# A change to a kernel

A Trainium2 kernel in Tile. Each change is traced through the code before it is run; then its result is given, and at the end why.

## The inputs

From the reference program:

~~~python
D_MODEL = 1024
BATCH = 1
SEQ = 2048
DEPTH = 1
CHUNK = 64
D_MIX = D_MODEL
N_MIXERS = 4
GROUP_W = D_MIX // N_MIXERS
S5_CH = 16
S5_G = GROUP_W // S5_CH
S5_P = 64
RW_HD = 64
RW_H = GROUP_W // RW_HD
RW_W_LORA = 64
RW_A_LORA = 64
RW_G_LORA = 128
RW_IN = 3 * GROUP_W + RW_W_LORA + RW_A_LORA + RW_G_LORA
RW_GN_EPS = 64e-5
SB_HD = 64
SB_H = GROUP_W // SB_HD
SB_QBLOCK = 128
ML_HD = 64
ML_H = GROUP_W // ML_HD
ML_CONV = 4
D_FF = 2816
FFN_CONV = 3
LN_EPS = 1e-5
DN_ALPHA = (2 * DEPTH) ** 0.25
DN_BETA = (8 * DEPTH) ** -0.25
IN_SIZES = (GROUP_W, RW_IN, GROUP_W, GROUP_W, GROUP_W, GROUP_W, GROUP_W, GROUP_W, GROUP_W, ML_H, ML_H)
N_IN = sum(IN_SIZES)
RW_SIZES = (GROUP_W, GROUP_W, GROUP_W, RW_W_LORA, RW_A_LORA, RW_G_LORA)
kernel_name = 'hybrid_s5_rwkv7_stickbreak_mlstm_convffn'
_first_inputs = setup_inputs
_narrow_inputs = setup_inputs
~~~

The reference program's inputs, by name, type and shape:

~~~text
x: float32 [1, 2048, 1024]
ln_in_g: float32 [1024]
ln_in_b: float32 [1024]
w_in: float32 [1, 1024, 3080]
s5_lambda_re: float32 [1, 16, 64]
s5_lambda_im: float32 [1, 16, 64]
s5_log_dt: float32 [1, 16]
s5_b_re: float32 [1, 16, 64, 16]
s5_b_im: float32 [1, 16, 64, 16]
s5_c_re: float32 [1, 16, 16, 64]
s5_c_im: float32 [1, 16, 16, 64]
s5_d: float32 [1, 256]
s5_w_glu: float32 [1, 256, 256]
s5_b_glu: float32 [1, 256]
rw_mu: float32 [1, 1024]
rw_w0: float32 [1, 256]
rw_w2: float32 [1, 64, 256]
rw_a0: float32 [1, 256]
rw_a2: float32 [1, 64, 256]
rw_g2: float32 [1, 128, 256]
rw_k_k: float32 [1, 256]
rw_k_a: float32 [1, 256]
rw_r_k: float32 [1, 4, 64]
rw_ln_g: float32 [1, 256]
rw_ln_b: float32 [1, 256]
ml_conv_w: float32 [1, 4, 512]
ml_conv_b: float32 [1, 512]
ml_b_i: float32 [1, 4]
ml_b_f: float32 [1, 4]
ml_ln_g: float32 [1, 256]
w_out: float32 [1, 1024, 1024]
ln1_g: float32 [1, 1024]
ln1_b: float32 [1, 1024]
ffn_w_up: float32 [1, 1024, 5632]
ffn_conv_w: float32 [1, 3, 2816]
ffn_conv_b: float32 [1, 2816]
ffn_w_down: float32 [1, 2816, 1024]
ln2_g: float32 [1, 1024]
ln2_b: float32 [1, 1024]
~~~

## The kernel

This version passes the check below. Parts that the changes do not touch are left out, as marked.

~~~python
import math
from contextlib import ExitStack, nullcontext
import concourse.bass as bass
import concourse.tile as tile
from concourse import mybir
from concourse.masks import make_identity
from concourse._compat import with_exitstack
F32 = mybir.dt.float32
F32R = mybir.dt.float32r
AF = mybir.ActivationFunctionType
ALU = mybir.AluOpType
AX = mybir.AxisListType
PSUM = bass.MemoryType.PSUM
# ... lines 14 to 16 left out
TB = 512
# ... lines 18 to 32 left out
def r32(ap):
    return ap.bitcast(F32)
class K:
    def __init__(self, ctx, tc, a, seq):
# ... lines 37 to 40 left out
        self.const = ctx.enter_context(tc.tile_pool(name="const", bufs=1))
        self.dram = ctx.enter_context(tc.tile_pool(name="dram", bufs=1, space=DRAM))
        self.ps = ctx.enter_context(tc.tile_pool(name="ps", bufs=1, space=PSUM))
# ... lines 44 to 47 left out
    def load_ffn_conv(self):
        nc, a = self.nc, self.a
        self.ffn_cw = self.const.tile([128, NFF, 3], F32, name="ffn_cw")
        for j in range(3):
            FCQ(nc).dma_start(self.ffn_cw[:, :, j], a["ffn_conv_w"][0, j].rearrange("(f p) -> p f", p=128))
        self.ffn_cb = self.const.tile([128, NFF], F32, name="ffn_cb")
        FCQ(nc).dma_start(self.ffn_cb, a["ffn_conv_b"][0].rearrange("(f p) -> p f", p=128))
    def psum(self, tag, bufs, name=None, shape=None):
        if tag == "mm":
            self.mmi += 1
            tag, bufs = f"m{self.mmi % self.mmn}", 1
        return self.ps.tile(shape or [128, 512], F32, tag=tag, bufs=bufs, name=name or tag)
    def rsqrt(self, pool, out, var, eps):
# ... lines 61 to 63 left out
        nc.gpsimd.tensor_scalar(t, var, eps, None, op0=ALU.add)
        nc.gpsimd.tensor_tensor(out, t, self.mhalf.to_broadcast([128, n]), op=ALU.pow)
    def layer_norm(self, pool, out, src, g, b, tmp, e1=None, e2=None):
        nc = self.nc
        st = pool.tile([128, 2, 6], F32, tag="ln_st", name="ln_st")
# ... lines 69 to 78 left out
        (e2 or nc.gpsimd).tensor_tensor(out, tmp, b, op=ALU.add)
# ... lines 80 to 83 left out
    def split(self, hi, lo, src, eng="act"):
        nc = self.nc
        if eng == "act":
            nc.scalar.copy(hi, src)
        else:
            nc.vector.tensor_copy(hi, src)
        nc.vector.tensor_tensor(lo, src, r32(hi), op=ALU.subtract)
    def transposed_split(self, src_tiles, hi, lo, tag="a", ks=range(KD)):
        nc = self.nc
        for k in ks:
            p = self.psum(tag, 2, name="tp_ps")
            for t, s in enumerate(src_tiles):
                nc.tensor.transpose(p[:, t * 128:(t + 1) * 128], s[:, k * 128:(k + 1) * 128], self.ident)
            self.split(hi[:, k, :], lo[:, k, :], p)
def load_w(K_, pool, src, c0, n, tag, bufs, rows=D, eng="act", dma=None,
# ... lines 99 to 104 left out
    for o in range(0, n, step):
        for k in range(0, kt, ks):
            cs, kk = slice(o, o + step), slice(k, k + ks)
            raw = (rawpool or pool).tile([128, ks, step], F32, tag=rtag or tag + "r", bufs=rbufs or bufs, name="wraw")
            (dma or nc.sync).dma_start(raw, src.rearrange("(k p) n -> p k n", p=128)[:, kk, c0 + o:c0 + o + step])
            if eng == "act":
                nc.scalar.copy(hi[:, kk, cs], raw)
            else:
                (nc.gpsimd if eng == "pool" else nc.vector).tensor_copy(hi[:, kk, cs], raw)
            (lo_eng or nc.vector).tensor_tensor(lo[:, kk, cs], raw, r32(hi[:, kk, cs]), op=ALU.subtract)
    return hi, lo
def mm3(nc, ps, pairs, start=True, **kw):
    n = len(pairs)
    for i, (lh, ll, rh, rl) in enumerate(pairs):
        nc.tensor.matmul(ps, lh, rh, start=start and i == 0, stop=False, **kw)
        nc.tensor.matmul(ps, lh, rl, start=False, stop=False, **kw)
        nc.tensor.matmul(ps, ll, rh, start=False, stop=i == n - 1, **kw)
def load_wo(K_, st):
    c = st.enter_context(K_.tc.tile_pool(name="oc", bufs=1, reuse_waits="tile", side="right"))
    ws = [load_w(K_, c, K_.a["w_out"][0], i * 512, 512, f"wo{i}", 1, rtag="y", rbufs=3, piece=128)
          for i in range(2)]
    def load_y(ti):
        y = c.tile([128, KD, 128], F32R, tag="y", bufs=3, name="y")
        K_.nc.sync.dma_start(r32(y), K_.yT_d.rearrange("(k p) t -> p k t", p=128)[:, :, ti * 128:ti * 128 + 128])
        yh = c.tile([128, KD, 128], F32R, tag="yh", bufs=2, name="yh")
        K_.split(yh, y, r32(y))
        return y, yh
    return ws, load_y, load_y(0)
def phase_o(K_, wo):
    tc, nc, a = K_.tc, K_.nc, K_.a
    ws, load_y, ny = wo
    nt = 4 * K_.ntb
    with tc.tile_pool(name="ow", bufs=2, reuse_waits="tile") as w:
        def load(ti):
            h = w.tile([128, D], F32, tag="h", bufs=4, name="h")
            nc.sync.dma_start(h, a["x"][0, ti * 128:ti * 128 + 128, :])
            return h
# ... lines 142 to 160 stand in the diff
            G(T[7], r[:, 1], r[:, 0], op=ALU.subtract)
            G(T[4], q[:, 1], T[6], op=ALU.subtract)
            for i, t in ((5, T[5]), (7, T[7]), (3, r[:, 1]), (6, T[6]), (4, T[4])):
                put(i, t)
        nxt, last = load(0), None
        gi = K_.bcast_row(w, a["ln_in_g"], D, "ln_in_g", OBQ)
        bi = K_.bcast_row(w, a["ln_in_b"], D, "ln_in_b", OBQ)
        nc.scalar.mul(gi, gi, ALPHA)
        nc.scalar.mul(bi, bi, ALPHA)
        for ti in range(nt):
            t0 = ti * 128
            y, yh = ny
            h, nxt = nxt, load(ti + 1) if ti + 1 < nt else None
            if ti + 1 < nt:
                ny = load_y(ti + 1)
            if ti == 0:
                g = K_.bcast_row(w, a["ln1_g"][0], D, "ln1_g", OBQ)
                b = K_.bcast_row(w, a["ln1_b"][0], D, "ln1_b", OBQ)
            nc.scalar.activation(h, h, AF.Identity, scale=K_.lnst[:, ti, 1:2], bias=K_.lnst[:, ti, 0:1])
            nc.gpsimd.tensor_tensor(h, h, gi, op=ALU.mult)
            nc.vector.tensor_tensor(h, h, bi, op=ALU.add)
            for d in range(2):
                p = K_.psum("mm", 3)
                mm3(nc, p, [(yh[:, k, :], y[:, k, :], ws[d][0][:, k, :], ws[d][1][:, k, :]) for k in range(KD)])
                ds = slice(d * 512, (d + 1) * 512)
                nc.vector.tensor_tensor(h[:, ds], h[:, ds], p, op=ALU.add)
            if last:
                channels(*last)
            K_.layer_norm(w, h, h, g, b, h, e2=OE2(nc, ti))
            nc.sync.dma_start(K_.h1_d[t0:t0 + 128, :], h)
            last = (ti, h)
        channels(*last)
def proj_cm(K_, wt, hT, ps):
    mm3(K_.nc, ps, [(wt[0][:, k, :], wt[1][:, k, :], hT[k][0], hT[k][1]) for k in range(KD)])
def proj_tm(K_, wt, hT, ps, i):
    ts = slice(i * 128, (i + 1) * 128)
    mm3(K_.nc, ps, [(hT[k][0][:, ts], hT[k][1][:, ts], wt[0][:, k, :], wt[1][:, k, :]) for k in range(KD)])
def mlstm_conv(K_, w, ps, halo, wts, bias):
# ... lines 199 to 202 left out
    nc.scalar.activation(cv, ps, AF.Identity, bias=bias, scale=wts[:, h:h + 1])
    for d in range(h - 1, -1, -1):
        o, wd = h - d, wts[:, d:d + 1]
        STT(cv[:, o:], ps[:, 0:TB - o], wd, cv[:, o:], op0=ALU.mult, op1=ALU.add)
        STT(cv[:, 0:o], halo[:, d:], wd, cv[:, 0:o], op0=ALU.mult, op1=ALU.add)
    nc.vector.tensor_copy(halo, ps[:, TB - h:])
    return cv
def phase_p(K_, st, st5):
# ... lines 211 to 213 left out
    c = st.enter_context(tc.tile_pool(name="pc", bufs=1, reuse_waits="tile", side="right"))
    w = st.enter_context(tc.tile_pool(name="pw", bufs=2, reuse_waits="tile", side="right"))
    if True:
# ... lines 217 to 220 left out
        def layer_in(tb):
            xs = []
            for i in range(4):
                ti = tb * 4 + i
                x = w.tile([128, D], F32, tag="x", bufs=4, name="x")
                nc.sync.dma_start(x, a["x"][0, ti * 128:ti * 128 + 128, :])
# ... lines 227 to 231 left out
                rs, nm = K_.lnst[:, ti, 1:2], K_.lnst[:, ti, 0:1]
                K_.rsqrt(w, rs, mv[:, 1:2], LN_EPS)
                STT(nm, mv[:, 0:1], -1.0, rs, op0=ALU.mult, op1=ALU.mult)
                TS(x, x, mv[:, 0:1], rs, op0=ALU.subtract, op1=ALU.mult)
# ... lines 236 to 238 left out
            for k in range(KD):
# ... lines 240 to 243 left out
                TS(u, p, g[:, k:k + 1], b[:, k:k + 1], op0=ALU.mult, op1=ALU.add)
                nc.scalar.copy(hi[:, k, :], u)
                last = (nc.gpsimd if k % 2 else nc.vector).tensor_tensor(lo[:, k, :], u, r32(hi[:, k, :]),
                                                                         op=ALU.subtract)
            K_.hold = last.ins
            nc.sync.dma_start(K_.hT_d[tb, 0], r32(hi))
            nc.sync.dma_start(K_.hT_d[tb, 1], r32(lo))
# ... lines 251 to 256 left out
        TS(omu, mu, -1.0, 1.0, op0=ALU.mult, op1=ALU.add)
# ... lines 258 to 262 left out
        EV = lambda bufs=4, dt=F32: w.tile([128, TB], dt, tag="ev", bufs=bufs, name="ev")
        for tb in range(K_.ntb):
            tcs = slice(tb * TB, (tb + 1) * TB)
            def cm(c0):
                wt = load_w(K_, w, w_in, c0, 128, "wc", PWB, rawpool=w, rtag="raw", rbufs=PRB, lo_eng=nc.gpsimd, dma=PWQ(nc))
# ... lines 268 to 270 left out
            def mixed(s):
# ... lines 272 to 274 left out
                STT(t[:, 1:], p[:, 0:TB - 1], mu[:, s:s + 1], t[:, 1:], op0=ALU.mult, op1=ALU.add)
                STT(t[:, 0:1], rhalo[:, s:s + 1], mu[:, s:s + 1], t[:, 0:1], op0=ALU.mult, op1=ALU.add)
                nc.vector.tensor_copy(rhalo[:, s:s + 1], p[:, TB - 1:])
                return t
            for hf in range(2):
                p = cm(OFF_S5 + hf * 128)
                zp = EV()
                nc.scalar.copy(zp.rearrange("p (j n) -> p j n", j=S5J), p.rearrange("p (n j) -> p j n", j=S5J))
# ... lines 283 to 285 left out
            for hp in range(2):
                ps_ = slice(hp * 128, (hp + 1) * 128)
                for q, (rows, bias) in enumerate(((slice(0, 64), w0), (slice(64, 128), a0))):
# ... lines 289 to 293 left out
            if tb == 0:
                K_.s5 = s5_setup(K_, st5.enter_context(tc.tile_pool(name="5c", bufs=1, reuse_waits="tile")))
# ... lines 296 to 304 left out
            yield
def phase_q(K_, st):
# ... lines 307 to 309 left out
    c = st.enter_context(tc.tile_pool(name="qc", bufs=1, reuse_waits="tile", side="right"))
    w = st.enter_context(tc.tile_pool(name="qw", bufs=2, reuse_waits="tile", side="right"))
# ... lines 312 to 322 left out
    EV = lambda bufs=3, dt=F32: w.tile([128, TB], dt, tag="ev", bufs=bufs, name="ev")
    for tb in range(K_.ntb):
        tcs = slice(tb * TB, (tb + 1) * TB)
        hT = []
        for q in range(4):
            hq = [w.tile([128, 2, TB], F32R, tag=f"hT{i}", bufs=4, name=f"hT{i}") for i in range(2)]
            for i in range(2):
                HTQ(nc).dma_start(r32(hq[i]), K_.hT_d[tb, i][:, 2 * q:2 * q + 2, :])
            hT += [(hq[0][:, k, :], hq[1][:, k, :]) for k in range(2)]
        def cm(c0):
            wt = load_w(K_, w, w_in, c0, 128, "wc", 2, rawpool=w, rtag="raw", rbufs=QRB, kpiece=4, eng=QENG, lo_eng=nc.gpsimd)
# ... lines 334 to 336 left out
        for i in range(4):
# ... lines 338 to 342 left out
            yield
        for i in range(2):
# ... lines 345 to 347 left out
            yield
# ... lines 349 to 353 left out
        yield
        for c0, dst in ((OFF_MLV, K_.xv_d), (OFF_SBV, K_.sv_d)):
            for hf in range(2):
                t = EV()
                nc.scalar.copy(t, cm(c0 + hf * 128))
# ... lines 359 to 363 left out
                nc.scalar.copy(v[:, :, 0:64], p.rearrange("p (n d) -> p n d", d=64))
# ... lines 365 to 368 left out
                yield
        for q, off in enumerate((OFF_SBK, OFF_SBQ)):
            for hp in range(2):
                p = cm(off + hp * 128)
                kh, kl = EV(dt=F32R), EV(dt=F32R)
                if q:
                    nc.scalar.mul(kh, p, 0.125)
                    STT(kl, p, 0.125, r32(kh), op0=ALU.mult, op1=ALU.subtract)
                else:
                    K_.split(kh, kl, p)
                nc.sync.dma_start(K_.sk_d[q, 0, hp, :, tcs], r32(kh))
                nc.sync.dma_start(K_.sk_d[q, 1, hp, :, tcs], r32(kl))
                yield
def phase_s(K_, st):
    tc, nc, a = K_.tc, K_.nc, K_.a
    nkb = K_.seq // 128
    c = st.enter_context(tc.tile_pool(name="sc", bufs=1, reuse_waits="tile"))
    w = st.enter_context(tc.tile_pool(name="sw", bufs=2, reuse_waits="tile"))
# ... lines 387 to 401 left out
    def scores(u, q):
        n, i = u["n"], u["i"]
        ns, lg = slice(TB - n, TB), K_.psum("a", 2)
# ... lines 405 to 407 left out
        nc.tensor.matmul(lgn, q[1], kt, start=False, stop=not u["first"])
        if u["first"]:
# ... lines 410 to 415 left out
        back = slice(TB, TB - n - 1 if n < TB else None, -1)
        p = u["prev"]
        nc.vector.tensor_tensor_scan(af[:, back], r[:, back], zero.to_broadcast([128, n + 1]),
                                     p["af"][:, TB - p["n"]:TB - p["n"] + 1] if p else 1.0, op0=ALU.mult, op1=ALU.add)
        (nc.gpsimd if i % 4 in WPP else nc.vector).tensor_tensor(be[:, ns], be[:, ns], af[:, TB - n + 1:], op=ALU.mult)
        u.update(be=be, af=af)
    def flip(u):
# ... lines 423 to 427 left out
        if i % 4 in EVA:
            nc.scalar.copy(wt[:, 0:n], p[:, 0:n])
# ... lines 430 to 432 left out
    def values(u):
        nonlocal last
# ... lines 435 to 439 left out
        with tc.issue_after(last) if last is not None else nullcontext():
            for j in range(nb):
                kb = u["k0"] // 128 + j
                m = nc.tensor.matmul(o, v[:, kb, h * 64:h * 64 + 64], u["wt"][:, j * 128:(j + 1) * 128],
                                     start=u["first"] and j == 0, stop=u["k0"] == 0 and j == nb - 1,
                                     skip_group_check=True)
        last = m.ins
        if u["k0"] == 0 and e == 1 and u["t"] % 4 == 3:
            y = w.tile([128, TB], F32, tag="y", name="y")
            nc.scalar.copy(y, g["av"])
            nc.sync.dma_start(K_.yT_d[512 + g["hp"] * 128:512 + g["hp"] * 128 + 128, g["cs"]], y)
    def step(i):
        if 0 <= i - TLAG < len(units):
            flip(units[i - TLAG])
        j = i - TLAG - VLAG
        if 0 <= j < len(units) and j % 2:
            for e in range(2):
                values(units[j - 1 + e])
    units = []
    for tb in range(K_.ntb):
        cs = slice(tb * TB, (tb + 1) * TB)
        sk = lambda q, y: K_.sk_d[q, y].rearrange("a (e p) t -> p (a e) t", p=64)[:, :, cs]
        dh, dl = (w.tile([128, 4, TB], F32R, tag=n, bufs=1, name=n) for n in ("qdh", "qdl"))
        for y in range(2):
            o = slice(y * 64, y * 64 + 64)
            nc.sync.dma_start(r32(kst[o, :, cs]), sk(0, y))
            nc.sync.dma_start(r32(dh[o]), sk(1, 0))
            nc.sync.dma_start(r32(dl[o]), sk(1, 1))
        nc.sync.dma_start(v[:, tb * 4:tb * 4 + 4, :], K_.sv_d.rearrange("(b p) n -> p b n", p=128)[:, tb * 4:tb * 4 + 4, :])
        for hp in range(2):
            g = dict(hp=hp, cs=cs)
            for t in range(tb * 4, tb * 4 + 4):
                prev = [None, None]
                for kc in range(tb, -1, -1):
                    for e in range(2):
                        h, first = hp * 2 + e, kc == tb
                        u = dict(g=g, t=t, e=e, h=h, k0=kc * TB, n=(t % 4 + 1) * 128 if first else TB, first=first,
                                 i=len(units), prev=prev[e])
                        prev[e] = u
                        units.append(u)
                        qs = slice(t % 4 * 128, t % 4 * 128 + 128)
                        scores(u, (dh[:, h, qs], dl[:, h, qs]))
                        step(u["i"])
                        yield u["n"] / TB
    n = len(units)
    for i in range(n, n + TLAG + VLAG):
        step(i)
        yield 1
def head_norm_tm(K_, w, h, nh, eps, tag, sq=None):
# ... lines 489 to 491 left out
    nc.vector.tensor_reduce(mu, h, axis=AX.X, op=ALU.add)
    nc.vector.tensor_scalar(mu, mu, 1.0 / 64, None, op0=ALU.mult)
    yield
    nc.vector.tensor_tensor(h, h, bc(mu), op=ALU.subtract)
# ... lines 496 to 505 left out
def phase_x(K_, st):
    tc, nc, a = K_.tc, K_.nc, K_.a
    L, NCH = 128, TB // 128
    c = st.enter_context(tc.tile_pool(name="xc", bufs=1, reuse_waits="tile", side="right"))
    w = st.enter_context(tc.tile_pool(name="xw", bufs=2, reuse_waits="tile", side="right"))
# ... lines 511 to 541 left out
    for tb in range(K_.ntb):
        cs = slice(tb * TB, (tb + 1) * TB)
# ... lines 544 to 567 left out
    def loads(tb):
        cs = slice(tb * TB, (tb + 1) * TB)
# ... lines 570 to 597 left out
    def store(tb, hn, hp):
        cs = slice(tb * TB, (tb + 1) * TB)
# ... lines 600 to 609 left out
    for tb in range(K_.ntb):
# ... lines 611 to 639 left out
        for c0 in range(0, NCH, 2):
            pc = K_.psum("mm", 3)
# ... lines 642 to 646 left out
            for i in range(c0, c0 + 2):
                new = []
# ... lines 649 to 693 left out
RC = 64
NRC = TB // RC
RW_C = math.exp(-0.5)
def phase_r(K_, st):
    tc, nc, a = K_.tc, K_.nc, K_.a
    TT, TS, STT = nc.vector.tensor_tensor, nc.vector.tensor_scalar, nc.vector.scalar_tensor_tensor
    c = st.enter_context(tc.tile_pool(name="rc", bufs=1, reuse_waits="tile"))
    w = st.enter_context(tc.tile_pool(name="rw", bufs=2, reuse_waits="tile"))
    col = lambda name, n: c.tile([128, n], F32, name=name)
    H = (slice(0, 64), slice(64, 128))
# ... lines 704 to 780 left out
    def zin(tb, s, tag, bufs=1):
# ... lines 782 to 784 left out
    T = lambda tag, bufs=1: w.tile([128, TB], F32, tag=tag, bufs=bufs, name=tag)
    def pre(tb, hp, u):
# ... lines 787 to 796 left out
        nc.gpsimd.tensor_tensor(rn, rn, K_.mhalf.to_broadcast([128, 8]), op=ALU.pow)
# ... lines 798 to 822 left out
        pb = K_.psum(PRET, 1 if PRET == "m2" else 2)
        nc.tensor.matmul(pb, rkb[:, hp, :], k2, start=True, stop=True)
        bo = T("bo", 3)
        TT(bo, vz, pb, op=ALU.mult)
        u.update(kn=kn, rz=rz, vz=vz, W=W, we=we, BK=BK, bo=bo)
        yield
    def front(tb, hp, u):
# ... lines 830 to 836 left out
        for q in range(2):
            ps = [K_.psum("a", 2) for _ in range(2)]
# ... lines 839 to 893 left out
        u.update(AR=AR, GB=GB, AL=AL, TWm=TWm, sv=sv)
        yield
    def back(tb, hp, u):
        AR, GB, AL, we, bo, sv = (u[n] for n in ("AR", "GB", "AL", "we", "bo", "sv"))
        ps_ = slice(hp * 128, (hp + 1) * 128)
# ... lines 899 to 902 left out
        def prod(lhsT, rhs):
            p = K_.psum("b", 2)
            for cc in range(NRC):
                for e in range(2):
                    nc.tensor.matmul(p[H[e], cc * RC:(cc + 1) * RC], lhsT[H[e], cc], rhs[H[e], cc],
# ... lines 908 to 910 left out
        for i in range(2):
# ... lines 912 to 914 left out
            nc.scalar.copy(flat(Y), p)
            if i == 0:
                p = prod(Y, Wm)
                wn = t64("W32")
                TT(flat(wn), flat(Wm), p, op=ALU.subtract)
            p = prod(Wm, Y)
            tn = t64(("T32", "T64")[i])
            TT(flat(tn), flat(Tm), p, op=ALU.subtract)
            Tm, Wm = tn, wn
            yield
        Z = w.tile([128, NRC, 128], F32, tag="Z", bufs=1, name="Z")
        for q in range(2):
            p = K_.psum("b", 2)
            for i in range(4):
                for e in range(2):
                    nc.tensor.matmul(p[H[e], i * 128:(i + 1) * 128], Tm[H[e], q * 4 + i],
                                     GB[H[e], q * 4 + i, 1:3, :].rearrange("p y l -> p (y l)"), start=True, stop=True)
            nc.scalar.copy(Z[:, q * 4:q * 4 + 4].rearrange("p c m -> p (c m)"), p)
        yield
        PQ = [w.tile([128, NRC, 128], F32, tag=f"PQ{e}", bufs=1, name=f"PQ{e}") for e in range(2)]
        for q in range(2):
            ps = [K_.psum("b", 2) for _ in range(2)]
            for i in range(4):
                for e in range(2):
                    nc.tensor.matmul(ps[e][:, i * 128:(i + 1) * 128], AL[H[e], q * 4 + i], Z[H[e], q * 4 + i],
                                     start=True, stop=True)
            for e in range(2):
                TT(PQ[e][:, q * 4:q * 4 + 4], AR[e][:, q * 4:q * 4 + 4, 1:3, :].rearrange("p c y l -> p c (y l)"),
                   ps[e].rearrange("p (c m) -> p c m", m=128), op=ALU.subtract)
        yield
        hn = w.tile([128, NRC, RC], F32, tag="hn", bufs=1, name="hn")
        HC = NRC // 2
        for cc in range(NRC):
            if cc % HC == 0:
                pc = K_.psum("c", 1)
                py = [pc[:, e * HC * RC:(e + 1) * HC * RC] for e in range(2)]
            cs = slice(cc % HC * RC, (cc % HC + 1) * RC)
            for e in range(2):
                nc.tensor.matmul(py[e][:, cs], PQ[e][:, cc], sv[e][:, cc], start=True, stop=True)
                if tb + 1 < K_.ntb or cc + 1 < NRC:
                    nxt = sv[e][H[e], (cc + 1) % NRC]
                    wc = we[H[e], cc:cc + 1]
                    if e:
                        nc.scalar.activation(nxt, py[e][H[e], cs], AF.Identity, scale=wc)
                    else:
                        TS(nxt, py[e][H[e], cs], wc, None, op0=ALU.mult)
                if cc % HC == HC - 1:
                    nc.scalar.copy(flat(hn[H[1 - e], cc + 1 - HC:cc + 1]), py[e][H[1 - e], :])
        yield
# ... lines 964 to 966 left out
        for cc in range(NRC):
            for e in range(2):
                nc.tensor.matmul(p[H[e], cc * RC:(cc + 1) * RC], hn[H[1 - e], cc], idh[1 - e], start=True, stop=True)
        y = T("y")
        nc.scalar.activation(y, p, AF.Identity, scale=c1(lng), bias=c1(lnb))
        TT(y, y, bo, op=ALU.add)
# ... lines 973 to 976 left out
        yield
    us = [(tb, hp, {}) for tb in range(K_.ntb) for hp in range(2)]
    yield from pre(*us[0])
    for i, u in enumerate(us):
        if i + 1 < len(us):
            yield from pre(*us[i + 1])
        yield from front(*u)
        if i:
            yield from back(*us[i - 1])
    yield from back(*us[-1])
# ... lines 987 to 996 left out
def s5_setup(K_, c):
    tc, nc, a = K_.tc, K_.nc, K_.a
    TT, TS, STT = nc.vector.tensor_tensor, nc.vector.tensor_scalar, nc.vector.scalar_tensor_tensor
    if True:
        EA = c.tile([128, 8, 2, 128], F32, name="s5_EA")
        CR = c.tile([128, 8, 5, 32], F32, name="s5_CR")
        CI = c.tile([128, 8, 5, 32], F32, name="s5_CI")
        MT = c.tile([128, 8, 128], F32, name="s5_MT")
        cs = c.tile([128, 8, S5N], F32, name="s5_cos")
        sn = c.tile([128, 8, S5N], F32, name="s5_sin")
        rho = c.tile([128, 8], F32, name="s5_rho")
        with tc.tile_pool(name="5s", bufs=1, reuse_waits="tile") as s:
# ... lines 1009 to 1022 left out
            for i, n in enumerate(("c_re", "c_im")):
# ... lines 1024 to 1034 left out
            TS(k, th, 1.0 / (2.0 * math.pi), big, op0=ALU.mult, op1=ALU.add)
            TS(k, k, big, None, op0=ALU.subtract)
            nc.vector.tensor_copy(r, th)
            for v in _two_pi_parts():
                STT(r, k, -v, r, op0=ALU.mult, op1=ALU.add)
# ... lines 1040 to 1044 left out
            TS(r, r, math.pi / 2, None, op0=ALU.add)
# ... lines 1046 to 1049 left out
            t1, t2, zr, zi, rd = st("t1"), st("t2"), st("zr"), st("zi"), st("rd")
            TT(t1, lr, lr, op=ALU.mult)
            TT(t2, li, li, op=ALU.mult)
            TT(rd, t1, t2, op=ALU.add)
            nc.vector.reciprocal(rd, rd)
            am = st("am")
            TS(am, ar, 1.0, None, op0=ALU.subtract)
            TT(t1, am, lr, op=ALU.mult)
            TT(t2, ai, li, op=ALU.mult)
            TT(t1, t1, t2, op=ALU.add)
            TT(zr, t1, rd, op=ALU.mult)
            TT(t1, ai, lr, op=ALU.mult)
            TT(t2, am, li, op=ALU.mult)
            TT(t1, t1, t2, op=ALU.subtract)
            TT(zi, t1, rd, op=ALU.mult)
            gr, gi = st("gr", (128, 8, 4, 32)), st("gi", (128, 8, 4, 32))
            u1, u2 = st("u1", (128, 8, 32)), st("u2", (128, 8, 32))
# ... lines 1067 to 1070 left out
            def cmul(orr, oi, xr, xi, yr, yi, w1, w2):
                TT(w1, xr, yr, op=ALU.mult)
                TT(w2, xi, yi, op=ALU.mult)
                TT(w1, w1, w2, op=ALU.subtract)
                TT(w2, xr, yi, op=ALU.mult)
                TT(oi, xi, yr, op=ALU.mult)
                TT(oi, oi, w2, op=ALU.add)
                nc.vector.tensor_copy(orr, w1)
            v1, v2 = u1[:, :, 0:16], u2[:, :, 0:16]
            xr, xi = st("xr", (128, 8, 16)), st("xi", (128, 8, 16))
            cmul(xr, xi, br, bi, bc(zr, 16), bc(zi, 16), v1, v2)
            for e in range(2):
                es = slice(e * 64, e * 64 + 64)
                nc.vector.tensor_copy(gr[es, :, 3, e * 16:e * 16 + 16], xr[es])
                nc.vector.tensor_copy(gi[es, :, 3, e * 16:e * 16 + 16], xi[es])
            for j in (2, 1, 0):
                cmul(gr[:, :, j], gi[:, :, j], gr[:, :, j + 1], gi[:, :, j + 1], bc(ar, 32), bc(ai, 32), u1, u2)
            for i, dst in ((0, CR), (1, CI)):
                for f in range(2):
# ... lines 1090 to 1092 left out
                    for e in range(2):
                        es = slice(e * 64, e * 64 + 64)
# ... lines 1095 to 1099 left out
            for t in range(4):
                cmul(CR[:, :, t + 1], CI[:, :, t + 1], CR[:, :, t], CI[:, :, t], bc(ar, 32), bc(na, 32), u1, u2)
            for f in range(8):
# ... lines 1103 to 1105 left out
                nc.scalar.copy(EA[:, f].rearrange("p e m -> p (e m)"), p[:, 0:256])
            for q in range(2):
                p = K_.psum("b", 2)
                for f in range(4):
                    g = q * 4 + f
                    for j in range(S5J):
                        o = p[j * 32:j * 32 + 32, f * 128 + j * 32:f * 128 + 128]
                        n = S5J - j
                        for i, (b_, c_) in enumerate(((gr, CR), (gi, CI))):
                            nc.tensor.matmul(o, b_[:, g, 3, :], c_[:, g, 0:n, :].rearrange("p t c -> p (t c)"),
                                             start=i == 0, stop=i == 1)
                for j in range(S5J):
                    js = slice(j * 32, j * 32 + 32)
                    nc.vector.tensor_copy(MT[js, q * 4:q * 4 + 4, j * 32:],
                                          p[js].rearrange("p (f m) -> p f m", m=128)[:, :, j * 32:])
            for f in range(8):
                STT(MT[:, f], K_.ident, dd[:, f:f + 1], MT[:, f], op0=ALU.mult, op1=ALU.add)
            TT(t1, mag, mag, op=ALU.mult)
            TT(rho, t1, t1, op=ALU.mult)
            c2, s2 = st("c2"), st("s2")
            cmul(c2, s2, co, si, co, si, t1, t2)
            cmul(cs[:, :, 0], sn[:, :, 0], c2, s2, c2, s2, t1, t2)
            w1, w2 = st("w1", (128, 8, S5N // 2)), st("w2", (128, 8, S5N // 2))
            m = 1
            while m < S5N:
                lo, hi = slice(0, m), slice(m, 2 * m)
                b8 = lambda t: t[:, :, m - 1:m].to_broadcast([128, 8, m])
                cmul(cs[:, :, hi], sn[:, :, hi], cs[:, :, lo], sn[:, :, lo], b8(cs), b8(sn), w1[:, :, lo], w2[:, :, lo])
                m *= 2
    return EA, CR, CI, MT, cs, sn, rho
def s5_main(K_, st):
    tc, nc, a = K_.tc, K_.nc, K_.a
    TT = nc.vector.tensor_tensor
    EA, CR, CI, MT, cs, sn, rho = K_.s5
    w = st.enter_context(tc.tile_pool(name="5w", bufs=1, reuse_waits="tile"))
# ... lines 1141 to 1150 left out
    def states(tb, q):
# ... lines 1152 to 1158 left out
        fs = slice(q * 4, q * 4 + 4)
# ... lines 1160 to 1166 left out
        C, S = cs[:, fs], sn[:, fs]
        T = lambda n: w.tile([128, 4, S5N], F32, tag=n, bufs=1, name=n)
        rr, ri, x1, x2 = T("rr"), T("ri"), T("x1"), T("x2")
        TT(rr, C, v3(pe[0]), op=ALU.mult)
        TT(x1, S, v3(pe[1]), op=ALU.mult)
        TT(rr, rr, x1, op=ALU.add)
        TT(ri, C, v3(pe[1]), op=ALU.mult)
        TT(x2, S, v3(pe[0]), op=ALU.mult)
        TT(ri, ri, x2, op=ALU.subtract)
        for i, t in ((0, rr), (1, ri)):
            for f in range(4):
                g = q * 4 + f
                nc.vector.tensor_tensor_scan(t[:, f, :], rho[:, g:g + 1].to_broadcast([128, S5N]), t[:, f, :],
                                             Sx[i][:, g, 0:1], op0=ALU.mult, op1=ALU.add)
        TT(x1, C, rr, op=ALU.mult)
        TT(x2, S, ri, op=ALU.mult)
        TT(Sx[0][:, fs, 1:], x1, x2, op=ALU.subtract)
        TT(x1, S, rr, op=ALU.mult)
        TT(x2, C, ri, op=ALU.mult)
        TT(Sx[1][:, fs, 1:], x1, x2, op=ALU.add)
# ... lines 1187 to 1212 left out
            p = K_.psum("mm", 3)
            for k in range(2):
                nc.tensor.matmul(p, wgl[:, k, hf * 128:hf * 128 + 128], yc[:, k, :], start=k == 0, stop=k == 1)
            sg = w.tile([128, TB], F32, tag="sg", name="sg")
            nc.scalar.activation(sg, p, AF.Sigmoid, bias=bgl[:, hf:hf + 1])
            so = w.tile([128, TB], F32, tag="so", name="so")
            TT(so.rearrange("p (n j) -> p j n", j=S5J), jn(sg), jn(yc[:, hf, :]), op=ALU.mult)
            nc.sync.dma_start(K_.yT_d[hf * 128:hf * 128 + 128, tb * TB:(tb + 1) * TB], so)
    units = [(tb, q) for tb in range(K_.ntb) for q in range(2)]
    for i in range(len(units) + 3):
        if i < len(units):
            states(*units[i])
        if 0 <= i - 1 < len(units):
            outputs(*units[i - 1])
        if i >= 4 and i % 2 == 0:
            glu(i // 2 - 2)
        yield
# ... lines 1230 to 1350 stand in the diff
    w_dn = a["ffn_w_down"][0].rearrange("(j e p) (d c) -> j e p d c", e=2, p=128, d=2)
    banks = [0]
    def bank():
        t = ("m0", "a", "b", "m1", "a", "b", "m2", "c")[banks[0] % 8]
        banks[0] += 1
        return K_.psum(t, 2 if t in "ab" else 1)
    with tc.tile_pool(name="db", bufs=DBB, reuse_waits="tile") as wb, tc.tile_pool(name="da", bufs=2, reuse_waits="tile") as wa, \
            tc.tile_pool(name="dc", bufs=1, reuse_waits="tile") as c, tc.tile_pool(name="dw", bufs=2, reuse_waits="tile") as w:
        def load_b(i):
            ts = []
            for j in range(NFP):
                l = wb.tile([128, 512], F32R, tag="dbl", name="dbl")
                h = wb.tile([128, 512], F32R, tag="dbh", name="dbh")
                if i in (1, 2, 3):
                    src = w_dn[j, i > 1][:, i == 3, :]
                    r = wb.tile([128, 512], F32, tag="dbr", bufs=3, name="dbr")
                else:
                    src = K_.wt_d[{5: 0, 6: 1, 7: 2, 4: 3}[i], :, j, :]
                    r = r32(l)
# ... lines 1370 to 1373 left out
        def load_a(i, fb, ch):
            l = wa.tile([128, NFP, 256], F32R, tag="dal", name="dal")
            h = wa.tile([128, NFP, 256], F32R, tag="dah", name="dah")
            nc.sync.dma_start(r32(l), K_.ad_d[i - 1, fb, ch])
            K_.split(h, l, r32(l))
            return h, l
        def finish(ti, t):
            t0 = ti * 128
            h = w.tile([128, D], F32, tag="hres", bufs=3, name="hres")
            nc.sync.dma_start(h, K_.h1_d[t0:t0 + 128, :])
            STT(t, h, ALPHA, t, op0=ALU.mult, op1=ALU.add)
            K_.layer_norm(w, t, t, g2, b2, t, e2=nc.vector if FL2(ti) else None)
            nc.sync.dma_start(out[0, t0:t0 + 128, :], t)
        Bn = load_b(DNO[0])
        An = load_a(DNO[0], 0, 0)
        accs = [[c.tile([128, D], F32, name=f"acc{e}{n}") for n in range(8)] for e in range(2)]
        steps = [(i, fb, ch) for i in DNO for fb in range(2) for ch in range(2)]
        g2 = K_.bcast_row(c, a["ln2_g"][0], D, "ln2_g")
        b2 = K_.bcast_row(c, a["ln2_b"][0], D, "ln2_b")
        for s, (i, fb, ch) in enumerate(steps):
            if s % 4 == 0:
                B = Bn
            ah, al = An
            if s + 1 < len(steps):
                An = load_a(*steps[s + 1])
            if s % 4 == 1 and s + 3 < len(steps):
                Bn = load_b(steps[s + 3][0])
            for t in range(2):
                n = fb * 4 + ch * 2 + t
                ts = slice(t * 128, t * 128 + 128)
                p = bank()
                mm3(nc, p, [(ah[:, j, ts], al[:, j, ts], *B[j]) for j in range(NFP)])
                x, y = accs[0][n], accs[1][n]
                x0, x1, y0, y1 = x[:, 0:512], x[:, 512:], y[:, 0:512], y[:, 512:]
                if i == 1:
                    nc.scalar.copy(x0, p)
# ... lines 1410 to 1420 stand in the diff
    dr = lambda name, *sh: k.dram.tile(list(sh), F32, name=name)
    k.z5_d = dr("z5_d", k.ntb, 2, 128, S5J, S5N)
    k.y5_d = dr("y5_d", k.ntb, 128, 8, S5N)
    k.hT_d = dr("hT_d", k.ntb, 2, 128, KD, TB)
    k.rz_d = dr("rz_d", k.ntb, 11, 128, TB)
    k.sk_d = dr("sk_d", 2, 2, 2, 128, seq)
    k.sv_d = dr("sv_d", seq, 256)
    k.xq_d = dr("xq_d", 4, 128, seq)
    k.xv_d = dr("xv_d", seq, 260)
    k.xo_d = dr("xo_d", 2, 128, seq)
    k.lnst = k.const.tile([128, seq // 128, 2], F32, name="lnst")
# ... lines 1432 to 1437 stand in the diff
    none = iter(())
    def ahead(g, n):
        while True:
            with tc.high_priority(n) if n else nullcontext():
                v = next(g, None)
            if v is None and g.gi_frame is None:
                return
            yield v or 1
    left, right = ExitStack(), ExitStack()
    s5 = none
    if "P" in parts:
        for tb, _ in enumerate(phase_p(k, right, left)):
            if tb == 0:
                s5 = ahead(s5_main(k, left), S5HP)
            for _ in range(S5_IN_P[tb]):
                next(s5, None)
        right.close()
    q = phase_q(k, right) if "Q" in parts else none
    nq = 15 * k.ntb if "Q" in parts else 0
    def qstep(n=1):
        nonlocal nq
        for _ in range(n):
            next(q, None)
            nq -= 1
    k.mmn = 2 if PRET == "m2" else 3
# ... lines 1463 to 1467 left out
    for i, _ in enumerate(r):
# ... lines 1469 to 1472 left out
    s = ahead(phase_s(k, left), SHP) if "S" in parts else none
    for _ in range(max(nq, 0)):
        qstep()
        for _ in range(SQ):
            next(s, None)
    for _ in q:
        pass
    right.close()
    x = ahead(phase_x(k, right), XHP) if "X" in parts else none
    acc, wo = XLEAD, []
    for n in s:
        acc += n * XRATE
        while acc >= 1 and not wo:
            acc -= 1
            if next(x, None) is None:
                right.close()
                wo = load_wo(k, right) if "O" in parts else [0]
    for _ in x:
        pass
    if not wo:
        right.close()
# ... lines 1494 to 1500 stand in the diff
    phase_d(k, out)
# ... lines 1502 to 1508 stand in the diff
SY, GQ, AQ = (lambda nc: nc.sync), (lambda nc: nc.gpsimd), (lambda nc: nc.scalar)
RHP, SHP, XHP, S5HP = 0, 0, 0, 30
FCQ, P1Q, P2Q = SY, SY, AQ
PWB, PRB, PWQ = 3, 3, SY
HTQ, ZQ, YQ, CQ = SY, SY, SY, SY
QRB, QENG = 2, "act"
WPP, EVA, TLAG, VLAG, SRB, SEB = (0, 1, 2), (0, 2), 4, 3, 4, 6
XST, XKE, XVP = (1, 3), "A", 0
XRATE, XLEAD = 0.7, 4
_INS = ["x", "ln_in_g", "ln_in_b", "w_in", "s5_lambda_re", "s5_lambda_im", "s5_log_dt", "s5_b_re", "s5_b_im",
        "s5_c_re", "s5_c_im", "s5_d", "s5_w_glu", "s5_b_glu", "rw_mu", "rw_w0", "rw_w2", "rw_a0", "rw_a2", "rw_g2",
        "rw_k_k", "rw_k_a", "rw_r_k", "rw_ln_g", "rw_ln_b", "ml_conv_w", "ml_conv_b", "ml_b_i", "ml_b_f", "ml_ln_g",
        "w_out", "ln1_g", "ln1_b", "ffn_w_up", "ffn_conv_w", "ffn_conv_b", "ffn_w_down", "ln2_g", "ln2_b"]
SEQ = 2048
def kernel(**inputs):
    import numpy as np
    import concourse.bacc as bacc
# ... lines 1526 to 1537 left out
~~~

## The check

Each version is built for the chip and then run in the instruction-level simulator with its race detector on. The run must end, and the outputs must be finite and agree with the reference within bounds. A version can fail by a data race, a semaphore race, a deadlock, NaN or inf, wrong values, a read of memory that it has not written, or a refusal by the build. The simulator fills memory that was never written with NaN and refuses most reads of bytes that still belong to an earlier tile. Tile gives a tile its slot at its first write; tiles of one tag take their slots in the order in which the code first writes them, while other ready work may be reordered; a deadlock over slots is found when the kernel is built.

## Change 1, to the kernel above

~~~diff
--- before.py
+++ after.py
@@ -142,19 +142,20 @@
         hrs = {}
         V, G = nc.vector.tensor_tensor, nc.gpsimd.tensor_tensor
         def channels(ti, h):
-            r = hrs[ti] = w.tile([128, 2, 4, 128], F32, tag="hr", bufs=5, name="hr")
+            r = hrs[ti] = w.tile([128, 2, 4, 128], F32, tag="hr", bufs=3, name="hr")
             for kh in range(2):
                 p = K_.psum("a", 2)
                 for k in range(4):
                     ks = slice((kh * 4 + k) * 128, (kh * 4 + k + 1) * 128)
                     nc.tensor.transpose(p[:, k * 128:(k + 1) * 128], h[:, ks], K_.ident)
                 nc.scalar.copy(r[:, kh].rearrange("p k t -> p (k t)"), p)
-            put = lambda i, t: nc.sync.dma_start(K_.bm_d[i - 1, ti // 8, :, :, ti % 4 * 128:ti % 4 * 128 + 128], t)
-            if ti % 8 < 4:
+            m = ti % 8 // 2 * 128
+            put = lambda i, t: nc.sync.dma_start(K_.bm_d[i - 1, ti // 8, :, :, m:m + 128], t)
+            if ti % 2 == 0:
                 put(1, r[:, 0])
                 put(2, r[:, 1])
                 return
-            q = hrs[ti - 4]
+            q = hrs[ti - 1]
             T = {i: w.tile([128, 4, 128], F32, tag="T", bufs=3, name="T") for i in (5, 6, 7, 4)}
             V(T[5], r[:, 0], q[:, 0], op=ALU.subtract)
             V(T[6], r[:, 1], T[5], op=ALU.subtract)
@@ -1230,121 +1231,173 @@
 DFF = 2816
 NFF = DFF // 128
 NFP = NFF // 2
-UPO, DNO = (1, 6, 2, 7, 5, 4, 3), (1, 6, 2, 7, 5, 3, 4)
-def first_moving(K_, pool):
-    T = lambda n: pool.tile([128, 4, 512], F32R, name=n)
-    raw = lambda: pool.tile([128, 4, 512], F32, tag="braw", bufs=2, name="braw")
-    return {i: (T(f"bh{i}"), T(f"bl{i}")) for i in (1, 6, 2)}, raw
+DNO = (1, 6, 2, 7, 5, 3, 4)
+def first_tiles(K_, pool):
+    B = {i: tuple(pool.tile([128, 4, 512], F32R, name=f"b{n}{i}") for n in "hl") for i in (1, 2)}
+    def raw(i):
+        return pool.tile([128, 4, 128], F32, tag=f"wr{i}", bufs=2 if i in (4, 7, 3) else 1, name=f"wr{i}")
+    return B, raw, lambda n, i: pool.tile([128, 4, 128], F32R, tag=f"w{n}{i}", name=f"w{n}{i}")
+def pairs(t, e):
+    return t.rearrange("p (n e c) -> p n e c", e=2, c=128)[:, :, e, :]
+def tiles4(t):
+    return t.rearrange("p (n c) -> p n c", c=128)
 def phase_u(K_, early):
     tc, nc, a = K_.tc, K_.nc, K_.a
-    Bs, braw = early
-    V, G = nc.vector.tensor_tensor, nc.gpsimd.tensor_tensor
+    Bs, raw, early_w = early
+    V = nc.vector.tensor_tensor
     STT = nc.vector.scalar_tensor_tensor
     w_up = a["ffn_w_up"][0].rearrange("(h k p) n -> h p k n", h=2, p=128)
     w_dn = a["ffn_w_down"][0].rearrange("(j e p) (d c) -> j e p d c", e=2, p=128, d=2)
-    banks = [0]
-    def bank():
-        t = ("m0", "a", "b", "m1", "a", "b", "m2", "c")[banks[0] % 8]
-        banks[0] += 1
-        return K_.psum(t, 2 if t in "ab" else 1)
-    with tc.tile_pool(name="ub", bufs=1, reuse_waits="tile") as wb, tc.tile_pool(name="uw", bufs=1, reuse_waits="tile") as ww, \
-            tc.tile_pool(name="uc", bufs=2, reuse_waits="tile", side="right") as w:
-        for i in (7, 5, 4, 3):
-            Bs[i] = tuple(wb.tile([128, 4, 512], F32R, name=f"b{n}{i}") for n in "hl")
+    units = [(fb, f) for fb in range(2) for f in range(NFF)]
+    N = len(units)
+    psb = lambda tags, n, bufs=1: K_.ps.tile([128, 512], F32, tag=tags[n % len(tags)],
+                                             bufs=2 if tags[n % len(tags)] in "ab" else 1, name="u_ps")
+    with tc.tile_pool(name="uw", bufs=1, reuse_waits="tile", side="right") as ww, \
+            tc.tile_pool(name="uc", bufs=2, reuse_waits="tile") as w:
+        for i in (6, 5, 7, 4, 3):
+            Bs[i] = tuple(ww.tile([128, 4, 512], F32R, name=f"b{n}{i}") for n in "hl")
+        late_w = lambda n, i: ww.tile([128, 4, 128], F32R, tag=f"w{n}{i}", name=f"w{n}{i}")
         cw, cb = K_.ffn_cw, K_.ffn_cb
         halo = w.tile([128, NFF, 2], F32, bufs=1, name="ffn_halo")
         nc.vector.memset(halo, 0.0)
-        def moving(fb):
-            for i in UPO:
-                h, l = Bs[i]
-                r = braw() if i in BRAW else r32(l)
-                nc.sync.dma_start(r, K_.bm_d[i - 1, fb])
-                nc.scalar.copy(h, r)
-                (V if i in BDV else G)(l, r, r32(h), op=ALU.subtract)
-        def weights(f):
-            L, H = ({i: ww.tile([128, 4, 128], F32R, tag=f"w{n}{i}", name=f"w{n}{i}") for i in range(1, 8)} for n in "lh")
-            r11, r12, r21, r22, s1, s2 = (ww.tile([128, 4, 128], F32, tag=f"wr{q}", name=f"wr{q}") for q in range(6))
+        raws, ws, st = {}, {}, {}
+        def moving(i, fb):
+            h, l = Bs[i]
+            nc.sync.dma_start(r32(l), K_.bm_d[i - 1, fb])
+            for q in range(2):
+                qs = slice(2 * q, 2 * q + 2)
+                nc.scalar.copy(h[:, qs], r32(l[:, qs]))
+                V(l[:, qs], r32(l[:, qs]), r32(h[:, qs]), op=ALU.subtract)
+        def fetch(n):
+            fb, f = units[n]
             us, gs = slice(f * 128, f * 128 + 128), slice(DFF + f * 128, DFF + f * 128 + 128)
-            for t, kh, cs in ((r11, 0, us), (r21, 0, gs), (r22, 1, gs), (r12, 1, us)):
-                nc.sync.dma_start(t, w_up[kh][:, :, cs])
-            G(s1, r21, r22, op=ALU.add)
-            G(s2, s1, r11, op=ALU.subtract)
-            G(r21, r11, r21, op=ALU.subtract)
-            l = {1: r11, 6: s2, 2: r12, 7: r21, 5: s1, 4: r22, 3: r12}
-            for i in UPO:
-                if i == 3:
-                    G(r12, r12, s2, op=ALU.subtract)
-                nc.scalar.copy(H[i], l[i])
-                (V if i in UDV else G)(L[i], l[i], r32(H[i]), op=ALU.subtract)
-            return {i: (H[i], L[i]) for i in L}
+            r = raws[n] = {i: raw(i) for i in (1, 2, 4, 7, 6, 5, 3)}
+            for i, kh, cs in ((1, 0, us), (4, 1, gs), (2, 1, us)) + (((7, 0, gs),) if fb == 0 else ()):
+                nc.sync.dma_start(r[i], w_up[kh][:, :, cs])
+            if fb:
+                for q, i in enumerate((6, 5, 7, 3)):
+                    nc.sync.dma_start(r[i], K_.su_d[f, q])
+        def sums(n):
+            r = raws[n]
+            V(r[5], r[7], r[4], op=ALU.add)
+            V(r[6], r[5], r[1], op=ALU.subtract)
+            V(r[7], r[1], r[7], op=ALU.subtract)
+            V(r[3], r[2], r[6], op=ALU.subtract)
+        def keep_sums(n):
+            for q, i in enumerate((6, 5, 7, 3)):
+                nc.sync.dma_start(K_.su_d[units[n][1], q], raws[n][i])
+        def weight(n, i):
+            if n >= N:
+                return
+            new = early_w if i in (1, 2, 6, 5) else late_w
+            h, l = ws[n, i] = new("h", i), new("l", i)
+            r = raws[n][i]
+            nc.scalar.copy(h, r)
+            V(l, r, r32(h), op=ALU.subtract)
+        def product(n, i, p, start):
+            (wh, wl), (bh, bl) = ws.pop((n, i)), Bs[i]
+            mm3(nc, p, [(wh[:, k, :], wl[:, k, :], bh[:, k, :], bl[:, k, :]) for k in range(4)], start,
+                skip_group_check=True)
+            weight(n + 1, i)
+            if n == NFF - 1:
+                moving(i, 1)
         def down_sums(j):
+            t = w.tile([128, 8, 256], F32, tag="wds", bufs=1, name="wds")
             for c in range(0, 512, 256):
-                t = w.tile([128, 8, 256], F32, tag="S", bufs=1, name="wds")
+                if c:
+                    t = w.tile([128, 8, 256], F32, tag="wds", bufs=1, name="wds")
                 for e in range(2):
                     nc.sync.dma_start(t[:, 2 * e:2 * e + 2], w_dn[j, e][:, :, c:c + 256])
                 b11, b12, b21, b22 = (t[:, n] for n in range(4))
                 t1, t2, t3, t4 = (t[:, 4 + n] for n in range(4))
-                G(t1, b12, b11, op=ALU.subtract)
-                G(t2, b22, t1, op=ALU.subtract)
-                G(t3, b22, b12, op=ALU.subtract)
-                G(t4, b21, t2, op=ALU.subtract)
+                V(t1, b12, b11, op=ALU.subtract)
+                V(t2, b22, t1, op=ALU.subtract)
+                V(t3, b22, b12, op=ALU.subtract)
+                V(t4, b21, t2, op=ALU.subtract)
                 nc.sync.dma_start(K_.wt_d[:, :, j, c:c + 256].rearrange("t p c -> p t c"), t[:, 4:8])
-        units = [(fb, f) for fb in range(2) for f in range(NFF)]
-        acts = []
-        wn = weights(0)
-        for n, (fb, f) in enumerate(units):
-            if f == 0:
-                moving(fb)
-            ws = wn
-            u = w.tile([128, 2 + 1024], F32, tag="u", name="u")
-            g = w.tile([128, 1024], F32, tag="g", name="g")
-            u0, u1, g0, g1 = u[:, 2:514], u[:, 514:], g[:, 0:512], g[:, 512:]
-            nc.gpsimd.tensor_copy(u[:, 0:2], halo[:, f, :])
-            pa, pb, pc = bank(), bank(), bank()
-            def product(i, p, start):
-                (wh, wl), (bh, bl) = ws[i], Bs[i]
-                mm3(nc, p, [(wh[:, k, :], wl[:, k, :], bh[:, k, :], bl[:, k, :]) for k in range(4)], start,
-                    skip_group_check=True)
-            product(1, pa, True)
-            nc.scalar.copy(g0, pa)
-            product(6, pb, True)
-            V(u1, g0, pb, op=ALU.add)
-            product(2, pa, False)
-            nc.scalar.copy(u0, pa)
-            if n + 1 < len(units):
-                wn = weights(units[n + 1][1])
-            product(7, pb, False)
-            V(g1, g0, pb, op=ALU.add)
-            product(5, pc, True)
-            V(g1, g1, pc, op=ALU.add)
-            product(4, pb, False)
-            V(g0, g0, pb, op=ALU.add)
-            product(3, pc, False)
-            V(u1, u1, pc, op=ALU.add)
+                yield
+        acts, stores = [], []
+        ds = iter(())
+        def activate(n):
+            nonlocal acts
+            fb, f = units[n]
+            u, g = st[n]["u"], st[n]["g"]
             cv = w.tile([128, 1024], F32, tag="cv", name="cv")
             nc.scalar.activation(cv, u[:, 2:], AF.Identity, bias=cb[:, f:f + 1], scale=cw[:, f, 2:3])
             for d in (1, 0):
                 STT(cv, u[:, d:d + 1024], cw[:, f, d:d + 1], cv, op0=ALU.mult, op1=ALU.add)
             if fb == 0:
-                nc.gpsimd.tensor_copy(halo[:, f, :], u[:, 1024:])
+                nc.scalar.copy(halo[:, f, :], u[:, 1024:])
             nc.scalar.activation(cv, cv, AF.Gelu_apprx_tanh)
             V(cv, cv, g, op=ALU.mult)
             acts.append(cv)
             if f % 2:
                 x, y = acts
                 acts, j = [], f // 2
-                a11, a21, a12, a22 = x[:, 0:512], x[:, 512:], y[:, 0:512], y[:, 512:]
+                a11, a21, a12, a22 = pairs(x, 0), pairs(x, 1), pairs(y, 0), pairs(y, 1)
                 S = w.tile([128, 4, 512], F32, tag="S", bufs=1, name="S")
-                s1, s2, s3, s4 = (S[:, q] for q in range(4))
+                s1, s2, s3, s4 = (tiles4(S[:, q]) for q in range(4))
                 V(s1, a21, a22, op=ALU.add)
                 V(s2, s1, a11, op=ALU.subtract)
                 V(s3, a11, a21, op=ALU.subtract)
                 V(s4, a12, s2, op=ALU.subtract)
                 for i, t in ((1, a11), (2, a12), (4, a22), (5, s1), (6, s2), (7, s3), (3, s4)):
-                    nc.sync.dma_start(K_.ad_d[i - 1, fb, :, :, j, :].rearrange("c p t -> p c t"),
-                                      t.rearrange("p (c t) -> p c t", c=2))
-                if fb == 0:
-                    down_sums(j)
+                    for c in range(2):
+                        nc.sync.dma_start(K_.ad_d[i - 1, fb, c, :, j, :].rearrange("p (n c) -> p n c", c=128), t[:, 2 * c:2 * c + 2, :])
+        for i in (1, 2):
+            moving(i, 0)
+        fetch(0)
+        sums(0)
+        for i in (1, 2, 6, 5, 7, 4, 3):
+            weight(0, i)
+            if i in (6, 5, 7, 4, 3):
+                moving(i, 0)
+        fetch(1)
+        for n in range(N + 1):
+            new, old = n < N, n > 0
+            if new:
+                fb, f = units[n]
+                u = w.tile([128, 2 + 1024], F32, tag="u", bufs=3, name="u")
+                g = w.tile([128, 1024], F32, tag="g", name="g")
+                st[n] = dict(u=u, g=g)
+                q = st[n]
+                u0, u1, g0, g1 = pairs(u[:, 2:], 0), pairs(u[:, 2:], 1), pairs(g, 0), pairs(g, 1)
+                nc.scalar.copy(u[:, 0:2], halo[:, f, :])
+                pb, pc = psb(("a", "a", "b"), n), psb(("m0", "m1"), n)
+                q.update(u1=u1, g0=g0, pb=pb, pc=pc)
+                pa = psb(("m2", "c"), n)
+                product(n, 1, pb, True)
+                nc.scalar.copy(u0, tiles4(pb))
+                product(n, 2, pa, True)
+                V(u0, u0, tiles4(pa), op=ALU.add)
+                if n + 1 < N and units[n + 1][0] == 0:
+                    sums(n + 1)
+            if old:
+                o = st[n - 1]
+                product(n - 1, 4, o["pb"], False)
+                nc.scalar.copy(o["g0"], tiles4(o["pb"]))
+            if new:
+                product(n, 6, pb, False)
+                nc.scalar.copy(u1, tiles4(pb))
+                product(n, 5, pc, True)
+            if old:
+                product(n - 1, 3, o["pc"], False)
+                V(o["u1"], o["u1"], tiles4(o["pc"]), op=ALU.add)
+            if new:
+                product(n, 7, pb, False)
+                nc.scalar.copy(g1, tiles4(pb))
+                V(g1, g1, tiles4(pc), op=ALU.add)
+                if n + 1 < N and units[n + 1][0] == 0:
+                    keep_sums(n + 1)
+                if n + 2 < N:
+                    fetch(n + 2)
+            if old:
+                activate(n - 1)
+                if units[n - 1][0]:
+                    if units[n - 1][1] % 2 == 0:
+                        ds = down_sums(units[n - 1][1] // 2)
+                    next(ds, None)
+                del st[n - 1]
 def phase_d(K_, out):
     tc, nc, a = K_.tc, K_.nc, K_.a
     V, STT = nc.vector.tensor_tensor, nc.vector.scalar_tensor_tensor
@@ -1410,11 +1463,11 @@
                 for o, q in {6: ((x1, x0),), 2: ((x0, x0),), 7: ((y0, x1),), 5: ((y1, y0), (x1, x1)), 3: ((x1, x1),),
                              4: ((y0, y0),)}.get(i, ()):
                     V(o, q, p, op=ALU.add)
-                ti = fb * 8 + ch * 2 + t
+                ti = fb * 8 + (ch * 2 + t) * 2
                 if i == 3:
                     finish(ti, x)
                 if i == 4:
-                    finish(ti + 4, y)
+                    finish(ti + 1, y)
 @with_exitstack
 def kern(ctx: ExitStack, tc: tile.TileContext, a: dict, out: bass.AP, seq: int, parts="PQRXSOF"):
     k = K(ctx, tc, a, seq)
@@ -1432,6 +1485,7 @@
     k.gt_d = dr("gt_d", 8, seq)
     k.yT_d = a["yT"] if "yT" in a else k.dram.tile([D, seq], F32, name="yT_d")
     k.h1_d = a["h1"] if "h1" in a else k.dram.tile([seq, D], F32, name="h1_d")
+    k.su_d = dr("su_d", NFF, 4, 128, 4, 128)
     k.bm_d = dr("bm_d", 7, 2, 128, 4, 512)
     k.ad_d = dr("ad_d", 7, 2, 2, 128, NFP, 256)
     k.wt_d = dr("wt_d", 4, 128, NFP, 512)
@@ -1494,7 +1548,7 @@
         wo = load_wo(k, right) if "O" in parts else [0]
     left.close()
     with tc.tile_pool(name="fe", bufs=1, reuse_waits="tile") as early:
-        first = first_moving(k, early)
+        first = first_tiles(k, early)
         phase_o(k, wo)
         right.close()
         phase_u(k, first)
@@ -1502,7 +1556,7 @@
 OBQ, OE2 = (lambda nc: nc.sync), (lambda nc, t: None)
 FL2 = lambda t: t % 2 == 1
 FCB = 3
-UDV, BRAW, BDV, DBB = (1, 6, 2, 5), (1, 6, 7, 4), (1, 6, 7, 4), 17
+DBB = 17
 QSTEP = 5
 S5_IN_P, S5Q, QLEFT, SQ = (1, 2, 2, 2), 1, 8, 2
 PRET = "a"
~~~

### Trace

1. Hunks, in order.
 - `channels`: tag `hr` goes from 5 to 3 buffers, the column offset becomes `m = ti % 8 // 2 * 128`, and the pairing becomes `hrs[ti - 1]`.
 - `first_moving` becomes `first_tiles`: moving tiles for products 1 and 2, raw weight tags `wr1`..`wr7`, and eight early split weight tiles.
 - `phase_u` is pipelined across units. It adds `raws`, `ws`, `st`, new PSUM tag rotations, and the scratch `su_d`. `down_sums` moves to `fb == 1`.
 - `ad_d` stores become one per `c`, over 128-token pairs.
 - `phase_d`: `ti` is remapped, with `finish(ti + 1, y)`.
 - `kern`: `su_d` of shape (22, 4, 128, 4, 128) is allocated and `first_tiles` is called. Constants are trimmed.

2. `channels`. For ti=0, `put(1, r[:, 0])` and `put(2, r[:, 1])` write columns 0:128. For ti=1, m is again 0 and the other five indices are written from `r` and `q = hrs[0]`. For ti=7, m=384, and for ti=8 the second index becomes 1 with m=0. All seven planes are covered. At most `hrs[ti-1]` and `hrs[ti]` are needed together, so three `hr` slots suffice. Even 128-token tiles are now the first operand half and odd tiles the second.

3. Does the rest follow that layout? `pairs(t, e)` takes 128-token tile 2n+e of the 1024 tokens, so `u0` is the even tiles. An `ad_d` store for c takes `t[:, 2 * c:2 * c + 2, :]`, which is pairs 2c and 2c+1. In `phase_d`, fb=1, ch=1, t=1 gives ti = 8 + 3*2 = 14, with y at 15. The map closes.

4. Do the products still sum correctly? Write Pi for product i.
 - Before: u0=P1+P2, u1=P1+P6+P5+P3, g1=P1+P6+P7+P5, g0=P1+P6+P7+P4.
 - After: `pb` holds P1 and `u0` copies it, then P2 comes from `pa`. `product(n, 6, pb, False)` makes u1=P1+P6. `product(n, 7, pb, False)` makes P1+P6+P7, and `g1` adds `pc`=P5.
 - One iteration later P4 joins `pb` for `g0`, and P3 joins `pc`, so u1 gains P5+P3.
 - The formulas agree. Continuing a bank without a new start adds where the written bit is set, as the Trainium skill's PSUM page states, and nothing starts a new group in that bank in between.

5. PSUM slots. `pb` tags are a, a, b for n=0, 1, 2, and n=3 returns to the first `a` slot, whose unit 0 was last read in iteration 1. `pc` alternates m0 and m1: unit 0's m0 is last read by `V(o["u1"], ...)` in iteration 1, before n=2 claims it. `pa` alternates m2 and c. The tags total eight banks (m0, m1, m2, c, two a, two b), so they fit PSUM, and by the last reads above no slot wait points backwards.

6. Slots of the split weights. Each tag holds one slot, and `weight(n + 1, i)` comes after the matmuls of `product(n, i)`. Products 4 and 3 of unit n-1 run in iteration n, and their successors `weight(n, 4)` and `weight(n, 3)` follow them. Product order within each tag matches first-write order, so no wait points backwards.

7. Slots of the raw tiles. In iteration n, `fetch(n + 2)` follows `weight(n+1, i)` for i=1, 2, 6, 5, 7, so one slot is enough for 1, 2, 6 and 5. Raw 4 and raw 3 of unit n+1 are read only in iteration n+1, and those tags have two slots. For `fb == 0`, raw 5 and 6 are first written in `sums`, after their old readers. No deadlock shows here.

8. `u` has three slots and `g` two. At iteration n only units n-1 and n are live. `halo[:, f, :]` is written in iteration f+1 and read for fb=1 at n=f+22, so it is ready. `moving(i, 1)` runs at n=21, after that unit's last use of `Bs[i]`.

9. `down_sums` for fb=1: f=0 creates j=0 and does c=0, f=1 does c=256, and f=20, 21 do j=10. All of `wt_d` is written before `phase_d` reads it.

10. Space in `phase_u`, in bytes per partition.
 - Early pool: 4*8192 + 10*2048 + 8*2048 = 69632.
 - `uw`: 10*8192 + 6*2048 = 94208.
 - `uc`: three `u` at about 4128 (12384), plus `g` 8192, `cv` 8192, `S` 8192, `wds` 8192 and the halo 192, giving 45344.
 - Sum: 209184, against about 212,800 usable after the SBUF page's 16 KiB scratch. About 3,600 remain for `const`.
 - Printed `const` tiles `ffn_cw`, `ffn_cb` and `lnst` take about 512. The others are left out, so this does not close fully, but nothing printed exceeds the limit.

11. Who writes `su_d` before it is read? The only writer is `keep_sums(n)`, which stores to `K_.su_d[units[n][1], q]`. Its only call is `keep_sums(n + 1)` under `if n + 1 < N and units[n + 1][0] == 0`.
 - First trip, n=0: `keep_sums(1)` writes f=1.
 - A middle trip, n=10: writes f=11.
 - Last storing trip, n=20: `keep_sums(21)` writes f=21. At n=21, `units[22][0]` is 1 and nothing is stored.
 So the rows written are 1 to 21.

12. Does the prologue store row 0? It reads `fetch(0)`, `sums(0)`, then `weight(0, i)` and `moving(i, 0)`, then `fetch(1)`. `sums(0)` only computes in SBUF, and no `keep_sums(0)` appears. `su_d` is new in this diff, so unchanged left-out lines cannot name it.

13. The reader: at n=20, `fetch(22)` has units[22]=(1, 0), so it loads `K_.su_d[0, q]` for q=0..3 into raw 6, 5, 7 and 3. `sums(22)` is skipped because its condition wants fb=0, so nothing replaces those values. Row 0 is memory filled with NaN. At n=21, `product(21, 6, ...)` calls `weight(22, 6)`, whose `nc.scalar.copy(h, r)` takes these raws into the weights, which feed `pb`, u1, g1, g0 and the outputs for tokens 1024 onward.

14. Weighing: the missing row 0 of `su_d` is certain on every schedule. The builder sees a DRAM tile with writers and may well accept it, and the simulator's NaN fill then likely shows the fault. It could instead be reported as an unwritten read at the DMA, which is the nearest alternative. The space margin of step 10 is only a possibility. The forecast is a failure showing as NaN from unit 22.

Verdict before the run: it produces NaN or inf (chance of passing: 3 in 100).

### Result

The version produced NaN or inf.

~~~text
NonfiniteError: su_d_83 has 65536 nan elements, 100%
~~~

## Trying a fix

Steps 11 to 13 found this fault: `su_d_83` is `su_d`, and 65536 is 128*4*128, one full plane of unwritten row 0 at `fetch(22)`. The repair must supply `keep_sums(0)` after `sums(0)`; no other printed row lacks its store.

~~~diff
--- before.py
+++ after.py
@@ -1349,4 +1349,5 @@
         fetch(0)
         sums(0)
+        keep_sums(0)
         for i in (1, 2, 6, 5, 7, 4, 3):
             weight(0, i)
~~~

All 22 rows of `su_d` now have a writer before `fetch(22)`. The stores read raws 6, 5, 7 and 3 of unit 0 after `sums(0)`, and those slots are taken again only by later code, so no slot wait points backwards. No tile is added, so the space total stays. The second half of the units has not been seen to run, so a hidden fault there is the remaining risk, but the sums, banks and token map traced agree. Chance of passing: 90 in 100.

The patched version passed the check.

The run confirms that storing row 0 removes the NaN and that the second half then runs within the bounds; the patched version was not run on a chip. The patch cures the fault: it supplies missing data through four more stores in the prologue and gives up no part of the change. The same call just before `fetch(1)` would also serve, since the raw slots of unit 0 still hold the sums there.

## Why change 1 failed

The deciding rule, that never-written memory holds NaN, comes from the check's description. Before the change these sums did not pass through DRAM: `weights(f)` loaded the four blocks and formed the sums afresh for every unit of both halves. A chip would be harmed too, since unit 22 would multiply by whatever HBM held in the row that has no writer (not run).

The trace in hindsight. Steps 11 to 13 decided it.

Step 7 makes a false statement: "Raw 4 and raw 3 of unit n+1 are read only in iteration n+1". In iteration n, `sums(n + 1)` reads raw 4 in `V(r[5], r[7], r[4], op=ALU.add)`, and `keep_sums(n + 1)` reads raw 3 for first-half units. Two slots still suffice. In step 8, "`moving(i, 1)` runs at n=21" holds only with n as the unit passed to `product`: for products 4 and 3 of unit 21 the call comes in iteration 22. It still follows that unit's last use of `Bs[i]`.

Step 10 stayed open because other `const` tiles are left out; the build produced a program that ran, which settles the space. Step 14's doubt about how the fault is reported is settled too: as NaN found in `su_d` itself. The pass of the patched version bears out the sums, slots and token map of steps 2 to 9 as far as the check compares them.

To carry over. When a change caches per-unit results in DRAM for a later pass, list the indices stored by the pipelined loop and the indices loaded, and check the prologue separately: a call with `n + 1` never covers unit 0.
